# A change to a kernel

A Trainium2 kernel in raw Bass. Each change is traced through the code before it is run; then its result is given, and at the end why.

## The inputs

From the reference program:

~~~python
D_MODEL = 1024
BATCH = 1
SEQ = 512
DEPTH = 1
GLA_HEADS = 4
GLA_DK = 128
GLA_DV = 256
GLA_GATE_RANK = 16
GLA_TAU = 16.0
GLA_CHUNK = 64
NSA_HEADS = 8
NSA_GROUPS = 2
NSA_REP = NSA_HEADS // NSA_GROUPS
NSA_DH = 64
NSA_CMP_LEN = 32
NSA_CMP_STRIDE = 16
NSA_SLC_LEN = 64
NSA_N_SEL = 16
NSA_WINDOW = 512
NSA_Q_BLOCK = 128
D_FF = 2816
RMS_EPS = 1e-6
NEG = -1e30
GLA_QK_W = GLA_HEADS * GLA_DK
GLA_V_W = GLA_HEADS * GLA_DV
NSA_Q_W = NSA_HEADS * NSA_DH
NSA_KV_W = NSA_GROUPS * NSA_DH
NSA_GATE_W = NSA_HEADS * 3
IN_SPLITS = (GLA_QK_W, GLA_QK_W, GLA_V_W, GLA_V_W, GLA_GATE_RANK,
             NSA_Q_W, NSA_KV_W, NSA_KV_W, NSA_KV_W, NSA_KV_W, NSA_KV_W, NSA_KV_W,
             NSA_GATE_W, D_MODEL, D_MODEL)
IN_WIDTH = 4 * GLA_QK_W // 2 + 2 * GLA_V_W + GLA_GATE_RANK + NSA_Q_W + 6 * NSA_KV_W + NSA_GATE_W + 2 * D_MODEL
GRID_W = 64
D_MIX = D_MODEL
D_CONV = D_MIX // 2
D_ATTN = D_MIX - D_CONV
HEAD_DIM = 64
N_HEADS = D_ATTN // HEAD_DIM
CONV_WIDTH = 31
def setup_inputs(seed=0):
    out = dict(first_inputs(seed))
    for name, value in second_inputs(seed + 1).items():
        if name != "x":
            out[name + "_2"] = value
    return out
def setup_inputs(seed=0):
    import zlib
    import numpy as np
    out = dict(_drawn_inputs(seed))
    spreads = {}
    factors = {'nsa_cmp_pe_k': 8.0,
     'norm1_g_2': 8.0,
     'q_norm_g_2': 8.0,
     'k_norm_g_2': 8.0,
     'rpb_2': 8.0,
     'dw_bias_2': 20.001,
     'conv_ln_g_2': 29.197,
     'conv_ln_b_2': 31.276,
     'norm2_g_2': 5.865}
    for name, (base, spread) in spreads.items():
        noise = np.random.default_rng([zlib.crc32(name.encode()), seed]).standard_normal(out[name].shape)
        drawn = base * np.exp(spread * noise) if base else spread * noise
        out[name] = jnp.asarray(drawn.astype(out[name].dtype))
    for name, factor in factors.items():
        out[name] = (out[name] * factor).astype(out[name].dtype)
    return out
~~~

## The kernel

This version passes the check below. Parts that the changes do not touch are left out, as marked.

~~~python
from contextlib import ExitStack
import numpy as np
import concourse.bass as bass
from concourse import mybir
ALU = mybir.AluOpType
ACT = mybir.ActivationFunctionType
F32 = mybir.dt.float32
F32R = mybir.dt.float32r
I32 = mybir.dt.int32
AX = mybir.AxisListType
P = 128
S = 512
TT = S // P
D = 1024
KD = D // P
FF = 2816
KF = FF // P
EPS = 1e-6
NEG = -1e30
GH, DK, DV, RANK, TAU, CH = 4, 128, 256, 16, 16.0, 64
NCH = S // CH
NH, NG, DH = 8, 2, 64
NR = NH // NG
CL, CST = 32, 16
NCMP = (S - CL) // CST + 1
NCP = 32
GATE_ROW = 32
GW, GR, NAC = 64, 8, 16
NACH = 16
QC = 16
KC = 32
TAPS = 31
HP = TAPS // 2
# ... lines 34 to 41 stand in the diff
CB = 8
CW = CB * P
NBANK = 4
class Phase:
    def __init__(self, name, nt, k, c0, t0, b0):
        self.name, self.nt, self.k, self.c0, self.t0, self.b0 = name, nt, k, c0, t0, b0
# ... lines 48 to 51 left out
        self.nc4 = len(self.starts4)
# ... lines 53 to 58 left out
    def last_chunk(self, tile):
        return self.chunk_of(tile, self.k - 1)[0] + 1
# ... lines 61 to 67 left out
PH, NCHUNK, NTILE, NBLOCK = plan()
# ... lines 69 to 116 left out
def two_blocks_kernel(nc, A):
    with ExitStack() as ctx:
        def sb(name, shape, dt=F32, scope=ctx):
            return scope.enter_context(nc.sbuf_tensor(name, shape, dt))
        sems = {}
        def sem(name):
            if name not in sems:
                sems[name] = ctx.enter_context(nc.semaphore(name))
            return sems[name]
        xT = sb("xT", [P, KD, S])
# ... lines 127 to 129 left out
        aH = sb("aH", [P, KD, S], F32R)
        aL = sb("aL", [P, KD, S], F32R)
# ... lines 132 to 136 left out
        nr = sb("nr", [P, S])
# ... lines 138 to 140 left out
        pj = sb("pj", [P, 35, S], F32, sc1)
        kcT = sb("kcT", [P, NCP], F32, sc1)
        vcS = sb("vcS", [NG * NCP, P], F32, sc1)
# ... lines 144 to 146 left out
        hid = sb("hid", [P, 2, NCMP], F32, sc1)
        w2k = sb("w2k", [P, DH], F32, sc1)
        w2v = sb("w2v", [P, DH], F32, sc1)
        wa2 = sb("wa2", [RANK, GH * DK], F32, sc1)
# ... lines 151 to 155 left out
        xs = pj[:, 27:35, :].rearrange("p a s -> p (a s)").rearrange("p (t d) -> p t d", t=TT)
        with ExitStack() as gla:
            bT = sb("bT", [P, GH, S], F32, gla)
# ... lines 159 to 163 left out
            attnT = sb("attnT", [P, TT, P], F32, gla)
# ... lines 165 to 187 left out
        with ExitStack() as ffn:
            fH = sb("fH", [P, KF, S], F32R, ffn)
            fL = sb("fL", [P, KF, S], F32R, ffn)
            z2T = sb("z2T", [P, KD, S], F32, ffn)
        with ExitStack() as sc2:
# ... lines 193 to 196 left out
            bt = sb("bt", [P, NH, GR, BM], F32, sc2)
# ... lines 198 to 201 left out
            s2, p2 = sp2[:, 0:3], sp2[:, 3:6]
            vst = sp2[:, 0:TT]
            pT2 = sb("pT2", [P, 2, GR * KC], F32, sc2)
            nm2 = sb("nm2", [P, 16], F32, sc2)
            rs2 = sb("rs2", [P, 16], F32, sc2)
            spread = sb("spread", [NACH, NACH * DH], F32, sc2)
            o2 = nt_[:].rearrange("p (i d) -> p i d", i=TT)
        with ExitStack() as last:
            os_ = sb("os_", [P, TT, D], F32, last)
        B = [ctx.enter_context(nc.psum_tensor(f"bank{i}", [P, S], F32)) for i in range(8)]
        def cst(name):
            at, w = CT_AT[name]
            return ct[:, at:at + w]
        def vec(name, i=0):
            return pv[:, PV_AT[name] + i:PV_AT[name] + i + 1]
        ident, ones = cst("ident"), cst("ones")
        biasg = [cst("bias0"), cst("bias1")]
        biasc = cst("biasc").rearrange("p (i g n) -> p i g n", g=NG, n=NCP)
        maskc = cst("maskc").rearrange("p (i g n) -> p i g n", g=NG, n=NCP)
        maskn = cst("maskn").rearrange("p (i c) -> p i c", c=KC)
        GROUPS = [(g, br, i) for g in range(NG) for br in range(2) for i in range(TT)]
        NST = len(GROUPS)
        NSQ = NST + 1
        STEPS2 = [(pp, hf, i) for pp in range(2) for hf in range(2) for i in range(TT)]
        NS2 = len(STEPS2)
# ... lines 227 to 232 stand in the diff
        MBANK = (1, 7)
# ... lines 234 to 240 stand in the diff
                sp.dma_start(raw[:, c_slot, :], A["w"][:, bass.ds(block0 * P, CW)])\
                    .then_inc(sem(f"w_landed{c_slot}"), 16)
            for p in PH.values():
                n4 = p.nt // 4
                if p.c0 == 0:
                    for j in range(4):
                        load(j % 2, j - 1 if j >= 2 else None, p.starts4[j])
                with sp.Fori(1 if p.c0 == 0 else 0, n4) as it:
                    for j in range(p.nc4):
                        load((p.c0 + j) % 2, it * p.nc4 + (p.c0 + j - 1), it * p.blocks4 + (p.b0 + p.starts4[j]))
# ... lines 251 to 260 stand in the diff
                pool.wait_ge(sem("w_hi"), n)
                pool.tensor_tensor(wL[:, c_slot, :], raw[:, c_slot, :], wH[:, c_slot, :].bitcast(F32),
                                   ALU.subtract).then_inc(sem("w_lo"), 1)
            def lows(c0, c1):
                with pool.Fori(0, (c1 - c0) // 2) as it:
                    for j in range(2):
                        low((c0 + j) % 2, it * 2 + (c0 + j + 1))
                if (c1 - c0) % 2:
                    low((c1 - 1) % 2, c1)
            def add_residual(name):
                for kt in range(KD):
                    pool.wait_ge(sem(name + "_mul"), kt + 1)
                    pool.tensor_tensor(xT[:, kt, :], xT[:, kt, :], tmp[:, kt % 2, :], ALU.add).then_inc(sem(name), 1)
# ... lines 274 to 298 left out
            pool.wait_ge(sem("gla_fin"), 2 * GH)
# ... lines 300 to 305 left out
            pool.memset(bt[:], 0.0).then_inc(sem("bt_zero"), 1)
# ... lines 307 to 321 left out
            pool.wait_ge(sem("bt_landed"), 16 * QC)
# ... lines 323 to 332 left out
        def _(act):
            act.dma_start(ct[:], A["ct"]).then_inc(sem("ct_landed"), 16)
            act.dma_start(pv[:], A["pv"]).then_inc(sem("pv_landed"), 16)
            act.dma_start(wa2[:], A["wa2"]).then_inc(sem("small_landed"), 16)
# ... lines 337 to 340 left out
            for name, dst in (("w2k", w2k), ("w2v", w2v)):
                for g in range(NG):
                    act.dma_start(dst[g * DH:(g + 1) * DH], A[name]).then_inc(sem("small_landed"), 16)
            act.preload_act_table_set("natural_log_exp_and_others")
            def high(c_slot, landed, used):
                act.wait_ge(sem(f"w_landed{c_slot}"), landed)
                if used is not None:
                    act.wait_ge(sem("chunk_done"), used)
                act.activation(wH[:, c_slot, :], raw[:, c_slot, :], ACT.Copy).then_inc(sem("w_hi"), 1)
            def ahead(p, j, it=0, last=False):
                if last and p.c0 + p.nc4 * (p.nt // 4 - 1) + j + 2 >= NCHUNK:
                    act.wait_ge(sem("chunk_done"), it * p.nc4 + (p.c0 + j + 1))
                    return
                s = (p.c0 + j) % 2
                n = (p.c0 + j) // 2 + 2
                act.wait_ge(sem(f"w_landed{s}"), it * (p.nc4 * 8) + 16 * n)
                act.wait_ge(sem("chunk_done"), it * p.nc4 + (p.c0 + j + 1))
                act.activation(wH[:, s, :], raw[:, s, :], ACT.Copy).then_inc(sem("w_hi"), 1)
            def ahead_beside(p, j, it, per):
                s = (p.c0 + j) % 2
                act.wait_ge(sem(f"w_landed{s}"), it * (per * 8) + 16 * ((p.c0 + j) // 2 + 2))
                act.wait_ge(sem("chunk_done"), it * per + (p.c0 + j + 1))
                act.activation(wH[:, s, :], raw[:, s, :], ACT.Copy).then_inc(sem("w_hi"), 1)
            def gemm(p, evict=None, mid=None):
                def body(it, tiles, base, last=False, mid=None):
                    q = 0
                    for t in range(tiles):
                        while q < p.last_chunk(t):
                            ahead(p, base * p.nc4 // 4 + q, it, last)
                            q += 1
                        if mid is not None and t == 1:
                            mid()
                        if evict is not None:
                            evict(it, base + t)
                n4 = p.nt // 4
                if mid is not None:
                    body(0, 4, 0, mid=mid)
                    with act.Fori(1, n4) as it:
                        body(it, 4, 0)
                elif p.name == PHASES[-1][0]:
                    with act.Fori(0, n4 - 1) as it:
                        body(it, 4, 0)
                    body(n4 - 1, 4, 0, True)
                else:
                    with act.Fori(0, n4) as it:
                        body(it, 4, 0)
                if p.nt % 4:
                    body(0, p.nt % 4, n4 * 4)
# ... lines 389 to 394 left out
            def rsqrt(n, rows=P, r=nr):
                act.wait_ge(sem("nx_ready"), n)
                act.activation(r[0:rows, :], nx[0:rows, :], ACT.Ln).then_inc(sem("ln_ready"), 1)
                act.wait_ge(sem("ln_ready"), n)
                act.activation(r[0:rows, :], r[0:rows, :], ACT.Exp, scale=-0.5).then_inc(sem("nr_ready"), 1)
            def high_of_x(use, gain, ready=None, norm=None):
                for kt in range(KD):
                    if ready is not None:
                        act.wait_ge(sem(ready), kt + 1)
                    act.activation(aH[:, kt, :], xT[:, kt, :], ACT.Copy, scale=vec(gain, kt))\
                        .then_inc(sem(use + "_hi"), 1)
                for kt in range(KD if norm is not None else 0):
                    square(norm * KD + kt, lambda: xT[:, kt, :])
            high(0, 16, None)
# ... lines 409 to 432 stand in the diff
                act.wait_ge(sem("gla_head"), h + 1)
                act.activation(qe[:], bh, ACT.Exp, scale=1 / TAU).then_inc(sem("gla_exp"), 1)
                act.activation(ke[:], bh, ACT.Exp, scale=-1 / TAU).then_inc(sem("gla_exp"), 1)
                act.activation(dec[:], bT[:, bass.ds(h, 1), CH - 1::CH], ACT.Exp, scale=1 / TAU)\
                    .then_inc(sem("gla_exp"), 1)
                act.activation(tmp[:], pj[:, bass.ds(h * 2 + GV, 2), :], ACT.Copy).then_inc(sem("gla_v"), 1)
# ... lines 439 to 452 left out
            act.wait_ge(sem("gla_head"), GH + 1)
            act.activation(pj[:, GRR:GRR + KD, :], pj[:, GRR:GRR + KD, :], ACT.Silu).then_inc(sem("r_silu"), 1)
            act.preload_act_table_set("natural_log_exp_and_others")
            act.activation(rs4, bT[:], ACT.Ln).then_inc(sem("gla_rs"), 1)
            act.wait_ge(sem("gla_rs"), 1)
            act.activation(rs4, rs4, ACT.Exp, scale=-0.5).then_inc(sem("gla_rs"), 1)
            with act.Fori(0, NR) as r:
# ... lines 460 to 476 left out
                act.activation(pj[:, bass.ds(r + NQ, 1), :], B[4][:].unsqueeze(1), ACT.Copy).then_inc(sem("nsa_out"), 1)
            act.wait_ge(sem("gla_fin"), 2 * GH)
            for kt in range(KD):
                act.activation(aH[:, kt, :], pj[:, GRR + kt, :], ACT.Copy).then_inc(sem("og_hi"), 1)
            def gate(dst, tiles):
                act.wait_ge(sem("bank_free"), NBANK + PH["mgn"].t0 + tiles)
                act.activation(dst, dst, ACT.Sigmoid).then_inc(sem("gates_mix"), 1)
            gate(sg, KD)
            def gate_and_split():
                gate(sgn, 2 * KD)
                for kt in range(KD // 2):
                    act.activation(onH[:, kt, :], pj[:, NQ + kt, :], ACT.Copy).then_inc(sem("on_hi"), 1)
            gemm(PH["pg"], mid=gate_and_split)
            def high_mix(it, t):
                act.wait_ge(sem("bank_free"), it * 4 + (NBANK + PH["pn"].t0 + t + 1))
# ... lines 492 to 494 left out
            def square_of(p, u, src):
                def after(it, t):
                    square(u * KD + t, lambda: src[:, bass.ds(it * 4 + t, 1), :].rearrange("p o s -> p (o s)"), it,
                           (sem("bank_free"), it * 4 + (NBANK + p.t0 + t + 1)))
# ... lines 499 to 528 left out
            rsqrt(4)
            high_of_x("h3", "g_norm1", "res2", 4)
            p = PH["in2"]
            for t in range(8):
                ahead(p, t)
                if t == 1:
                    rsqrt(5)
# ... lines 536 to 546 stand in the diff
                .then_inc(sem("conv_mul"), 1)
            def taps(it, t, n):
                for u in range(t, t + n):
                    act.wait_ge(sem("conv_add"), it * 6 + u)
                    act.sem_inc(sem("act_held"), 1)
                    act.activation(tmp[:, u % 2, :], up[:, 3, bass.ds(it * 6 + u, S)], ACT.Copy,
                                   scale=pv[:, bass.ds(it * 6 + (w + u), 1)]).then_inc(sem("conv_mul"), 1)
            with act.Fori(0, 4) as it:
                for j in range(2):
                    ahead_beside(p, 8 + j, it, 2)
                    taps(it, 1 + 3 * j, 3)
                    act.wait_ge(sem("bank_free"), it * 2 + (NBANK + p.t0 + 9 + j))
# ... lines 559 to 562 left out
            def spread_values(j):
                act.wait_ge(sem("bank_free"), NBANK + p.t0 + 17 + j)
                if j:
                    act.wait_ge(sem("na_VT"), j)
                for i in range(TT):
                    act.activation(vst[:, i, :].rearrange("p (r c) -> p r c", r=GR),
                                   pk[:, 16 + j, :].rearrange("p (r c) -> p r c", r=GR)[:, :, KEY_BASE[i]:KEY_BASE[i] + KC],
                                   ACT.Copy).then_inc(sem("na_vst"), 1)
            def values(j):
                act.wait_ge(sem("na_VT"), j + 1)
                for b in range(2):
                    act.activation(VS[:, 2 * b:2 * b + 2, :, j * P:(j + 1) * P],
# ... lines 575 to 580 stand in the diff
            taps(0, 29, 2)
            values(0)
            spread_values(1)
            ahead(p, 18)
            values(1)
            act.preload_act_table_set("natural_log_exp_and_others")
            rsqrt(6, NACH, ssum)
# ... lines 588 to 593 left out
            with act.Fori(0, 2) as it:
                def queries_keys(pp):
                    act.activation(q2[:, pp, :].rearrange("p (i r c) -> p i r c", i=TT, r=GR),
                                   pk[:, bass.ds(it * 2 + (pp + 8), 1), :].rearrange("p o (r i c) -> p (o i) r c", r=GR, i=TT),
                                   ACT.Copy, scale=DH ** -0.5).then_inc(sem("na_qk"), 1)
# ... lines 599 to 629 left out
            for j in range(4):
                act.wait_ge(sem("conv_silu"), j + 1)
                act.activation(aH[:, j, :], yT[:, j, :], ACT.Copy).then_inc(sem("conv_hi"), 1)
            n4 = 6 * KD + 4
            gemm(PH["out2c"], lambda it, t: square(n4 + t, lambda: xT[:, bass.ds(it * 4 + t, 1), :].rearrange("p o s -> p (o s)"), it,
                                                   (sem("bank_free"), it * 4 + (NBANK + PH["out2c"].t0 + t + 1))))
# ... lines 636 to 646 stand in the diff
                for t in range(tiles):
                    if mid is not None and t == 2:
                        mid()
                    pe.wait_ge(sem("bank_free"), it * 4 + (p.t0 + base + t + 1))
                    bank = B[(p.t0 + base + t) % NBANK]
                    for k in range(p.k):
                        q, b = p.chunk_of(t, k)
                        q += base * p.nc4 // 4
                        s = (p.c0 + q) % 2
                        if b == 0:
                            pe.wait_ge(sem("w_lo"), it * p.nc4 + (p.c0 + q + 1))
                        if first is not None and t == 0:
                            pe.wait_ge(sem(first), k + 1)
                        hi, lo = wH[:, s, b * P:(b + 1) * P], wL[:, s, b * P:(b + 1) * P]
                        pe.matmul(bank[:], hi, H[:, k, :], start=(k == 0), stop=False)
                        pe.matmul(bank[:], hi, L[:, k, :], start=False, stop=False)
                        mm = pe.matmul(bank[:], lo, H[:, k, :], start=False, stop=(k == p.k - 1))
                        if b == CB - 1 or k == p.k - 1 and p.k != CB // 2:
                            mm.then_inc(sem("chunk_done"), 1)
            def gemm(p, H=aH, L=aL, first=None, mid=None):
                n4 = p.nt // 4
                if first is not None:
                    tile_products(p, 0, 0, 4, H, L, first, mid)
                with pe.Fori(0 if first is None else 1, n4) as it:
                    tile_products(p, it, 0, 4, H, L)
                if p.nt % 4:
                    tile_products(p, 0, n4 * 4, p.nt % 4, H, L)
            def beside(p, it, per, banks, units, ago):
                for u in units:
# ... lines 676 to 678 left out
                    if k == 0:
                        pe.wait_ge(sem("bank_free"), it * per + (NBANK + p.t0 + t - ago))
                        pe.wait_ge(sem("w_lo"), it * per + (p.c0 + t + 1))
                    hi, lo = wH[:, s, k * P:(k + 1) * P], wL[:, s, k * P:(k + 1) * P]
                    pe.matmul(bank[:], hi, aH[:, k, :], start=(k == 0), stop=False)
                    pe.matmul(bank[:], hi, aL[:, k, :], start=False, stop=False)
                    mm = pe.matmul(bank[:], lo, aH[:, k, :], start=False, stop=(k == KD - 1))
                    if k == KD - 1:
                        mm.then_inc(sem("chunk_done"), 1)
            def total(used, bank):
# ... lines 689 to 708 stand in the diff
                for l in range(CL):
                    for g in range(NG):
                        r = slice(g * DH, (g + 1) * DH)
# ... lines 712 to 728 stand in the diff
                pe.wait_ge(sem("gla_head"), h + 1)
                pe.wait_ge(sem("gla_v"), h + 1)
                for t in range(TT):
                    for e in range(2):
                        mm = pe.transpose(B[t // 2][:, (t % 2) * DV + e * P:(t % 2) * DV + (e + 1) * P],
                                          tmp[:, e, t * P:(t + 1) * P], ident)
                mm.then_inc(sem("gla_vT"), 1)
                at = [0]
                def gate_products():
                    n = R_UNITS[at[0]]
                    first = sum(R_UNITS[:at[0]])
# ... lines 740 to 742 left out
                pe.wait_ge(sem("gla_qk"), h * 3 + 3)
# ... lines 744 to 775 left out
            pe.wait_ge(sem("gla_head"), GH + 1)
            kT = (pj[:, KST, :], pj[:, KWT, :])
            vv = (vsS, vwS)
            with pe.Fori(0, NR) as r:
# ... lines 780 to 792 left out
                for k in range(NSQ + 2):
                    if k < NST:
                        g, br, i = GROUPS[k]
                        row = slice(g * DH, (g + 1) * DH)
                        if k < NG:
                            pe.wait_ge(sem("cmp_read"), r * NG + k + 1)
# ... lines 799 to 840 left out
            pe.wait_ge(sem("bank_free"), NBANK + PH["pg"].t0)
# ... lines 842 to 881 left out
            pe.wait_ge(sem("spread_landed"), 16)
# ... lines 883 to 887 left out
            pe.wait_ge(sem("bank_free"), NBANK + PH["out2n"].t0)
# ... lines 889 to 933 left out
                pe.wait_ge(sem("ln_add"), 3)
                pe.matmul(B[4][:], ones, ssum[:], start=True, stop=True).then_inc(sem("sum_ready"), 1)
            tile_products(p, 0, 0, 4, aH[:, KD // 2:], aL[:, KD // 2:], None, total_channels)
            tile_products(p, 0, 4, 4, aH[:, KD // 2:], aL[:, KD // 2:], None, lambda: total(6 * KD + 4, B[5]))
# ... lines 938 to 951 stand in the diff
            def link(ins):
                chain[0] += 1
                ins.then_inc(sem("dve_link"), 1)
                dve.wait_ge(sem("dve_link"), chain[0])
            dve.memset(nr[:, 0:1], 0.0).then_inc(sem("bank_free"), NBANK)
# ... lines 957 to 969 left out
            def add_square(n, it=0):
                dve.wait_ge(sem("sq_ready"), it * 4 + (n + 1))
                dve.wait_ge(sem("sq_used"), it * 4 + n)
                dve.tensor_tensor(ssum[:], ssum[:], sq[:, n % 2, :], ALU.add).then_inc(sem("sq_used"), 1)
            def norm(sums, n, bank):
                dve.wait_ge(sem("sum_ready"), sums)
                dve.tensor_scalar(nx[:], bank[:], 1.0 / D, EPS, ALU.mult, ALU.add).then_inc(sem("nx_ready"), 1)
# ... lines 977 to 986 left out
            def evict(p, write, groups=None):
                def body(it, base, tiles):
                    for t in range(tiles):
                        dve.wait_ge(sem("chunk_done"), it * p.nc4 + (p.c0 + base * p.nc4 // 4 + p.last_chunk(t)))
                        write(it, base + t, B[(p.t0 + base + t) % NBANK])
                n4 = p.nt // 4 if groups is None else groups
                with dve.Fori(0, n4) as it:
                    body(it, 0, 4)
                if groups is None and p.nt % 4:
                    body(0, n4 * 4, p.nt % 4)
            def normed_to(dst):
                def write(it, t, bank):
                    dve.tensor_tensor(dst[:, bass.ds(it * 4 + t, 1), :], bank[:].unsqueeze(1), nr[:].unsqueeze(1), ALU.mult)\
                        .then_inc(sem("bank_free"), 1)
                return write
            def copy_and_square(dst, u):
                def write(it, t, bank):
                    dve.tensor_scalar(dst[:, bass.ds(it * 4 + t, 1), :], bank[:], 1.0, None, ALU.mult).then_inc(sem("bank_free"), 1)
                    add_square(u * KD + t, it)
                return write
# ... lines 1007 to 1013 stand in the diff
            clear_sum(0)
# ... lines 1015 to 1045 stand in the diff
                dve.wait_ge(sem("chunk_done"), it * per + (p.c0 + t + 1))
                dve.tensor_tensor(pj[:, bass.ds(it * per + (first + t), 1), :], bank[:].unsqueeze(1), nr[:].unsqueeze(1), ALU.mult)\
                    .then_inc(sem("bank_free"), 1)
            def gate_tile(h, t):
                beside(PH["r"], h, 2, t, B[3], GRR)
            with dve.Fori(0, GH) as h:
                bh = bT[:, bass.ds(h, 1), :].rearrange("p o (n c) -> p (o n) c", c=CH)
# ... lines 1053 to 1057 left out
                    .then_inc(sem("gla_qk"), 1)
                dve.tensor_tensor(ke[:], pj[:, bass.ds(h + GK, 1), :], ke[:], ALU.mult).then_inc(sem("gla_qk"), 1)
                dve.wait_ge(sem("gla_exp"), h * 4 + 4)
                dve.tensor_tensor(kd[:], pj[:, bass.ds(h + GK, 1), :], kd[:], ALU.mult).then_inc(sem("gla_qk"), 1)
# ... lines 1062 to 1076 left out
                dve.wait_ge(sem("gla_qk"), h * 3 + 3)
                dve.tensor_scalar(pj[:, bass.ds(h + GQ, 1), :], B[0][:].unsqueeze(1), vec("gla_g", 0), None, ALU.mult)
                dve.tensor_scalar(pj[:, bass.ds(h + GK, 1), :], B[1][:].unsqueeze(1), vec("gla_g", 1), None, ALU.mult).then_inc(sem("gla_raw"), 1)
# ... lines 1080 to 1083 left out
            dve.wait_ge(sem("gla_head"), GH + 1)
            dve.wait_ge(sem("gates_ready"), 1)
            gview = gates[:].rearrange("p i (g r b) -> p r b i g", g=NG, r=NR)
            with dve.Fori(0, NR) as r:
                for g in range(NG):
                    dve.wait_ge(sem("cmp_s"), r * NG + g + 1)
                    dve.tensor_tensor(scS[:, :, g, :], B[2 + g][:, 0:TT * NCP].rearrange("p (i n) -> p i n", n=NCP),
                                      biasc[:, :, g, :], ALU.add).then_inc(sem("cmp_read"), 1)
                for k in range(NSQ + 1):
# ... lines 1093 to 1102 left out
                    if k == 0:
                        dve.wait_ge(sem("cmp_read"), r * NG + NG)
# ... lines 1105 to 1108 left out
                    if k == 2:
                        dve.wait_ge(sem("cmp_exp"), r + 1)
                        dve.tensor_reduce(rsum[:, 2], scS[:], AX.X, ALU.add).then_inc(sem("cmp_dve"), 1)
# ... lines 1112 to 1145 left out
                dve.tensor_tensor(oav, oav, otv, ALU.add).then_inc(sem("nsa_dve"), 1)
# ... lines 1147 to 1150 left out
                dve.tensor_tensor(oav, oav, otv, ALU.add).then_inc(sem("nsa_acc"), 1)
                dve.wait_ge(sem("gla_fin"), 2 * GH)
# ... lines 1153 to 1155 left out
            def times_gate(it, t, bank):
                s_ = sg[:, bass.ds(it * 4 + t, 1), :]
                dve.tensor_tensor(s_, bank[:], s_, ALU.mult).then_inc(sem("bank_free"), 1)
# ... lines 1159 to 1164 left out
            def add_gated(it, t, bank):
                dve.wait_ge(sem("bank_free"), it * 4 + (NBANK + PH["pn"].t0 + t - 1))
# ... lines 1167 to 1170 left out
                dve.tensor_tensor(s_, s_, tmp[:, t % 2, :].unsqueeze(1), ALU.add).then_inc(sem("bank_free"), 1)
# ... lines 1172 to 1174 left out
            dve.wait_ge(sem("bank_free"), NBANK + PH["pn"].t0)
# ... lines 1176 to 1197 left out
                        dve.wait_ge(sem("chunk_done"), it * 4 + (p.c0 + 2 * j + 1))
                        dve.wait_ge(sem(tag + "_fL"), it * 2 + (j + 1))
                        dve.tensor_tensor(sq[:, j, :], B[(p.t0 + 2 * j) % NBANK][:], nr[:], ALU.mult)\
                            .then_inc(sem("bank_free"), 1)
                        dve.wait_ge(sem("bank_free"), it * 4 + (NBANK + p.t0 + 2 * j + 1))
                        dve.sem_inc(sem(tag + "_gate"), 1)
                        dve.wait_ge(sem("chunk_done"), it * 4 + (p.c0 + 2 * j + 2))
                        dve.tensor_tensor(tmp[:, j, :], B[(p.t0 + 2 * j + 1) % NBANK][:], nr[:], ALU.mult)\
                            .then_inc(sem("bank_free"), 1)
                        dve.wait_ge(sem("bank_free"), it * 4 + (NBANK + p.t0 + 2 * j + 2))
# ... lines 1208 to 1234 left out
            def taps(it, t0, n):
                for t in range(t0, t0 + n):
                    for j in range(3):
                        w = PV_AT["dw"] + j * TAPS
                        dve.wait_ge(sem("conv_step"), it * 18 + (3 * (t - 1) + j + 1))
                        dve.scalar_tensor_tensor(yT[:, j, :], up[:, j, bass.ds(it * 6 + t, S)],
                                                 pv[:, bass.ds(it * 6 + (w + t), 1)], yT[:, j, :],
                                                 ALU.mult, ALU.add).then_inc(sem("conv_step"), 1)
            p = PH["in2"]
            def out_of_psum(it, t, bank):
                dve.wait_ge(sem("chunk_done"), it * 2 + (p.c0 + t + 1))
                dve.tensor_tensor(pk[:, bass.ds(it * 2 + t, 1), :], bank[:].unsqueeze(1), nr[:].unsqueeze(1), ALU.mult)\
                    .then_inc(sem("bank_free"), 1)
            with dve.Fori(0, 2) as two:
                for j in range(4):
                    dve.wait_ge(sem("chunk_done"), two * 4 + (p.c0 + 8 + j + 1))
                    dve.tensor_tensor(pk[:, bass.ds(two * 4 + (8 + j), 1), :], B[(p.t0 + j) % NBANK][:].unsqueeze(1),
                                      nr[:].unsqueeze(1), ALU.mult).then_inc(sem("bank_free"), 1)
                    for t in range(1 + 3 * j, 4 + 3 * j):
                        for c in range(3):
                            w = PV_AT["dw"] + c * TAPS
                            dve.wait_ge(sem("conv_step"), two * 36 + (3 * (t - 1) + c + 1))
                            dve.scalar_tensor_tensor(yT[:, c, :], up[:, c, bass.ds(two * 12 + t, S)],
                                                     pv[:, bass.ds(two * 12 + (w + t), 1)], yT[:, c, :],
                                                     ALU.mult, ALU.add).then_inc(sem("conv_step"), 1)
# ... lines 1260 to 1263 left out
            dve.tensor_scalar(nx[0:NACH, :], B[4][0:NACH, :], 1.0 / DH, EPS, ALU.mult, ALU.add).then_inc(sem("nx_ready"), 1)
# ... lines 1265 to 1315 left out
            for j in range(1, 4):
                if j > 1:
                    dve.wait_ge(sem("ln_add"), j - 1)
                dve.tensor_tensor(ssum[:], yT[:, 0, :] if j == 1 else ssum[:], yT[:, j, :], ALU.add).then_inc(sem("ln_add"), 1)
            def add_to_x(it, t, bank):
                x_ = xT[:, bass.ds(it * 4 + t, 1), :]
                dve.tensor_tensor(x_, bank[:].unsqueeze(1), x_, ALU.add).then_inc(sem("bank_free"), 1)
# ... lines 1323 to 1326 left out
            def attention_part(t):
                dve.wait_ge(sem("chunk_done"), p.c0 + t // 2 + 1)
                dve.tensor_tensor(xT[:, t, :], B[(p.t0 + t) % NBANK][:], xT[:, t, :], ALU.add).then_inc(sem("bank_free"), 1)
# ... lines 1330 to 1343 left out
            dve.tensor_scalar(nx[:], B[5][:], 1.0 / S, EPS, ALU.mult, ALU.add).then_inc(sem("nx_ready"), 1)
            newton(7)
            dve.wait_ge(sem("ln_cen"), 4)
            for j in range(4):
                dve.tensor_tensor(yT[:, j, :], yT[:, j, :], nr[:], ALU.mult).then_inc(sem("conv_val"), 1)
# ... lines 1349 to 1351 left out
            clear_sum(7)
            dve.wait_ge(sem("bank_free"), NBANK + PH["out2c"].t0)
            evict(PH["out2c"], add_and_square)
            for kt in range(KD):
# ... lines 1356 to 1366 stand in the diff
    def blocks(w):
        k, n = w.shape[0] // P, w.shape[1] // P
        return w.reshape(k, P, n, P).transpose(1, 2, 0, 3).reshape(P, -1)
    w = f["w_in"]
    z = np.zeros((D, P), np.float32)
    gw = 3 * NH
    at = np.cumsum([0, GH * DK, GH * DK, GH * DV, GH * DV, RANK, NH * DH] + 6 * [NG * DH] + [gw, D, D])
    sec = [w[:, at[i]:at[i + 1]] for i in range(len(at) - 1)]
# ... lines 1375 to 1381 stand in the diff
    stream = np.concatenate(
        [blocks(a) for a in (in1, sec[13], sec[14], f["w_proj_gla"], pn, f["w_out"],
                             pairs(f["w_ffn_gate"], f["w_ffn_up"]), f["w_ffn_down"],
                             f["w_in_2"], f["w_out_2"][D // 2:], f["w_out_2"][:D // 2], pairs(f["w_gate_2"], f["w_up_2"]), f["w_down_2"])]
        + [np.zeros((P, CW), np.float32)], 1)
# ... lines 1387 to 1417 left out
~~~

## The check

Each version is built for the chip and then run in the instruction-level simulator with its race detector on. The run must end, and the outputs must be finite and agree with the reference within bounds. A version can fail by a data race, a semaphore race, a deadlock, NaN or inf, wrong values, a read of memory that it has not written, or a refusal by the build. The simulator fills memory that was never written with NaN and refuses most reads of bytes that still belong to an earlier tile.

## Change 1, to the kernel above

~~~diff
--- before.py
+++ after.py
@@ -34,8 +34,9 @@
 BM = 2 * KC - QC
 RB_R, RB_C = 2 * GR - 1, 2 * NAC - 1
 KEY_BASE = [min(max(QC * i - NAC // 2, 0), GW - KC) for i in range(4)]
-GV, GQ, GK, MISC, NQ = 0, 8, 12, 16, 17
-KCT, VCT, VST, VWT, KST, KWT, GRR = 21, 22, 23, 24, 25, 26, 27
+GV, GQ, GK, MISC = 0, 8, 12, 16
+KCT, VCT, VST, VWT, KST, KWT, NQ, GRR = 17, 18, 19, 20, 21, 22, 23, 27
+IN1_EARLY, IN1_FIRST = 12, 15
 PHASES = [("in1", GRR, KD), ("r", KD, KD), ("mgn", 2 * KD, KD), ("pg", KD, KD), ("pn", KD, KD // 2),
           ("out1", KD, KD), ("gu1", 2 * KF, KD), ("dn1", KD, KF),
           ("in2", 20, KD), ("out2n", KD, KD // 2), ("out2c", KD, KD // 2), ("gu2", 2 * KF, KD), ("dn2", KD, KF)]
@@ -227,6 +228,10 @@
         def upd_bank(c):
             half = (c // 2) % 2
             return (B[6], B[7], B[4], B[2])[2 * (c // 4) + c % 2][:, half * DV:(half + 1) * DV]
+        OUT_AFTER = [[t] + ([3 + t] if t else []) for t in range(4)] + [[KD - 1]]
+        OUT_ORDER = [kt for a in OUT_AFTER for kt in a]
+        OUT_BANK = {kt: 4 + n % 4 for n, kt in enumerate(OUT_ORDER)}
+        ALPHA_BANK = (4, 5, 4, 6)
         R_UNITS = (4, 4, 5, 3)
         M_START, M_STEP, M_END = 3, (2, 2, 1, 1), 5
         M_OUT = (3, 9, 14)
@@ -234,7 +239,8 @@
         block = ctx.enter_context(nc.Block())
         @block.sync
         def _(sp):
-            sp.dma_start(xs, A["x"].rearrange("(t p) d -> p t d", p=P)).then_inc(sem("x_landed"), 16)
+            for t in range(TT):
+                sp.dma_start(xs[:, t, :], A["x"][t * P:(t + 1) * P, :]).then_inc(sem(f"x_landed{t}"), 16)
             def load(c_slot, c_wait, block0):
                 if c_wait is not None:
                     sp.wait_ge(sem("w_lo"), c_wait)
@@ -251,10 +257,11 @@
                 for j in range(p.nt % 4):
                     c = n4 * 4 + j
                     load((p.c0 + c) % 2, p.c0 + c - 1, p.b0 + c * CB)
-            sp.wait_ge(sem("out_even"), KD // 2)
-            sp.wait_ge(sem("out_odd"), KD // 2)
-            sp.dma_start(A["out"].rearrange("(t p) d -> p t d", p=P), os_[:]).then_inc(sem("stored"), 16)
-            sp.wait_ge(sem("stored"), 16)
+            for kt in OUT_ORDER:
+                sp.wait_ge(sem("out_odd" if kt % 2 else "out_even"), kt // 2 + 1)
+                c = slice(kt * P, (kt + 1) * P)
+                sp.dma_start(A["out"].rearrange("(t p) d -> p t d", p=P)[:, :, c], os_[:, :, c]).then_inc(sem("stored"), 16)
+            sp.wait_ge(sem("stored"), 16 * KD)
         @block.gpsimd
         def _(pool):
             def low(c_slot, n):
@@ -409,24 +416,43 @@
             high(1, 16, None)
             act.wait_ge(sem("pv_landed"), 16)
             high_of_x("h1", "g_mix_pre", "xT_ready", 0)
-            gemm(PH["in1"], mid=lambda: rsqrt(1))
+            def group(p, base, tiles=4):
+                for q in range(tiles * p.nc4 // 4):
+                    ahead(p, base * p.nc4 // 4 + q)
+            p = PH["in1"]
+            ahead(p, 0)
+            ahead(p, 1)
+            rsqrt(1)
+            ahead(p, 2)
+            ahead(p, 3)
+            with act.Fori(1, 3) as it:
+                for j in range(4):
+                    ahead(p, j, it)
             act.wait_ge(sem("gate_T"), 1)
             act.activation(gates[:], B[6][:].rearrange("p (t c) -> p t c", t=TT)[:, :, GATE_ROW:GATE_ROW + 3 * NH],
                            ACT.Sigmoid).then_inc(sem("gates_ready"), 1)
+            group(p, 12)
             act.wait_ge(sem("cmp_hid"), 1)
             for i in range(2):
                 act.activation(hid[:, i, :], B[7][:, i * 64:i * 64 + NCMP], ACT.Silu).then_inc(sem("hid_ready"), 1)
             act.preload_act_table_set("natural_log_exp_and_others")
-            act.wait_ge(sem("alpha_z"), GH)
-            for h in range(GH):
+            def log_gate(h):
+                act.wait_ge(sem("alpha_z"), h + 1)
                 if h >= 2:
                     act.wait_ge(sem("b_ready"), h - 1)
                 lnb = tmp[:, h % 2, :]
-                act.activation(lnb, B[h][:], ACT.Abs, bias=vec("b_alpha", h)).then_inc(sem("la_act"), 1)
+                act.activation(lnb, B[ALPHA_BANK[h]][:], ACT.Abs, bias=vec("b_alpha", h)).then_inc(sem("la_act"), 1)
                 act.wait_ge(sem("la_act"), 3 * h + 1)
                 act.activation(lnb, lnb, ACT.Exp, scale=-1.0).then_inc(sem("la_act"), 1)
                 act.wait_ge(sem("la_act"), 3 * h + 2)
                 act.activation(lnb, lnb, ACT.Ln, bias=1.0).then_inc(sem("la_act"), 1)
+            log_gate(0)
+            log_gate(1)
+            group(p, 16)
+            group(p, 20)
+            log_gate(2)
+            log_gate(3)
+            group(p, 24, 3)
             act.wait_ge(sem("b_ready"), GH)
             with act.Fori(0, GH) as h:
                 bh = bT[:, bass.ds(h, 1), :]
@@ -536,11 +562,6 @@
             act.wait_ge(sem("bank_free"), NBANK + p.t0 + 8)
             for j in range(4):
                 act.activation(pk[:, 4 + j, :], pk[:, 4 + j, :], ACT.Sigmoid).then_inc(sem("glu_sig"), 1)
-            act.wait_ge(sem("bt_zero"), 1)
-            for c in range(QC):
-                act.dma_start(bt[c::QC, :, :, c + 1:c + 1 + RB_C].rearrange("p h r c -> p (h r) c"), A["rpb"])\
-                    .then_inc(sem("bt_landed"), 16)
-            act.dma_start(spread[:], A["spread"]).then_inc(sem("spread_landed"), 16)
             w = PV_AT["dw"] + 3 * TAPS
             act.wait_ge(sem("conv_in"), 4)
             act.activation(yT[:, 3, :], up[:, 3, 0:S], ACT.Identity, scale=pv[:, w:w + 1], bias=vec("dw_bias", 3))\
@@ -575,6 +596,11 @@
                                    B[6 + b][:].rearrange("p (i v d) -> p i v d", i=2, v=2), ACT.Copy).then_inc(sem("na_VS"), 1)
             ahead(p, 16)
             taps(0, 25, 2)
+            act.wait_ge(sem("bt_zero"), 1)
+            for c in range(QC):
+                act.dma_start(bt[c::QC, :, :, c + 1:c + 1 + RB_C].rearrange("p h r c -> p (h r) c"), A["rpb"])\
+                    .then_inc(sem("bt_landed"), 16)
+            act.dma_start(spread[:], A["spread"]).then_inc(sem("spread_landed"), 16)
             ahead(p, 17)
             taps(0, 27, 2)
             spread_values(0)
@@ -636,11 +662,21 @@
             act.preload_act_table_set("natural_log_exp_and_others")
             high_of_x("h4", "g_norm2")
             swiglu(PH["gu2"], "ff2", 8)
-            gemm(PH["dn2"])
-            for kt in range(0, KD, 2):
-                act.wait_ge(sem("outT"), kt + 1)
-                act.activation(os_[:, :, kt * P:(kt + 1) * P], B[4 + kt % 4][:].rearrange("p (t d) -> p t d", t=TT), ACT.Copy)\
-                    .then_inc(sem("out_even"), 1)
+            p = PH["dn2"]
+            def token_major(kts):
+                for kt in kts:
+                    if kt % 2 == 0:
+                        act.wait_ge(sem("outT"), OUT_ORDER.index(kt) + 1)
+                        act.activation(os_[:, :, kt * P:(kt + 1) * P], B[OUT_BANK[kt]][:].rearrange("p (t d) -> p t d", t=TT),
+                                       ACT.Copy).then_inc(sem("out_even"), 1)
+            with act.Fori(0, 1) as it:
+                for j in range(p.nc4):
+                    ahead(p, j, it)
+            for t in range(4):
+                for q in range(3):
+                    ahead(p, 3 * t + q, 1, True)
+                token_major(OUT_AFTER[t])
+            token_major(OUT_AFTER[4])
         @block.tensor
         def _(pe):
             def tile_products(p, it, base, tiles, H, L, first=None, mid=None):
@@ -689,20 +725,24 @@
                 pe.wait_ge(sem("sq_used"), used)
                 pe.matmul(bank[:], ones, ssum[:], start=True, stop=True).then_inc(sem("sum_ready"), 1)
             pe.wait_ge(sem("ct_landed"), 16)
-            pe.wait_ge(sem("x_landed"), 16)
-            for kt in range(KD):
-                if kt >= 4:
-                    pe.wait_ge(sem("xT_ready"), kt - 3)
-                for t in range(TT):
-                    mm = pe.transpose(B[4 + kt % 4][:, t * P:(t + 1) * P], xs[:, t, kt * P:(kt + 1) * P], ident)
-                mm.then_inc(sem("xT_psum"), 1)
-            pe.wait_ge(sem("xT_ready"), KD)
-            gemm(PH["in1"], first="h1_lo", mid=lambda: total(KD, B[4]))
-            pe.wait_ge(sem("bank_free"), NBANK + PH["r"].t0)
+            for t in range(TT):
+                pe.wait_ge(sem(f"x_landed{t}"), 16)
+                for kt in range(KD):
+                    mm = pe.transpose(B[kt][:, t * P:(t + 1) * P], xs[:, t, kt * P:(kt + 1) * P], ident)
+                    if t == TT - 1:
+                        mm.then_inc(sem("xT_psum"), 1)
+            p = PH["in1"]
+            def group(g, tiles=4, **kw):
+                tile_products(p, 0, 4 * g, tiles, aH, aL, **kw)
+            group(0, first="h1_lo", mid=lambda: total(KD, B[4]))
+            with pe.Fori(1, 3) as it:
+                tile_products(p, it, 0, 4, aH, aL)
+            pe.wait_ge(sem("bank_free"), NBANK + p.t0 + 8)
             for tile, bank, name in ((VST, B[4], "v_T"), (VWT, B[5], "v_T"), (MISC, B[6], "gate_T")):
                 for t in range(TT):
                     mm = pe.transpose(bank[:, t * P:(t + 1) * P], pj[:, tile, t * P:(t + 1) * P], ident)
                 mm.then_inc(sem(name), 1)
+            group(3)
             pe.wait_ge(sem("small_landed"), 16 * 9)
             pe.wait_ge(sem("kin_ready"), 4)
             for i, w1 in enumerate((w1k, w1v)):
@@ -712,17 +752,27 @@
                         mm = pe.matmul(B[7][r, i * 64:i * 64 + NCMP], w1[r, l, :], kin[i][r, l, :],
                                        start=(l == 0), stop=(l == CL - 1))
             mm.then_inc(sem("cmp_hid"), 1)
-            for h in range(GH):
-                pe.matmul(B[h][:], wa2[:, h * DK:(h + 1) * DK], pj[0:RANK, MISC, :], start=True, stop=True)\
+            def log_gate(h):
+                pe.matmul(B[ALPHA_BANK[h]][:], wa2[:, h * DK:(h + 1) * DK], pj[0:RANK, MISC, :], start=True, stop=True)\
                     .then_inc(sem("alpha_z"), 1)
+            pe.wait_ge(sem("v_S"), 2)
+            log_gate(0)
+            log_gate(1)
+            group(4)
             pe.wait_ge(sem("hid_ready"), 2)
-            pe.wait_ge(sem("v_S"), 2)
+            pe.wait_ge(sem("gates_ready"), 1)
+            pe.wait_ge(sem("b_ready"), 2)
             for g in range(NG):
                 r = slice(g * DH, (g + 1) * DH)
-                pe.matmul(B[4][r, 0:NCMP], w2k[r, :], hid[r, 0, :], start=True, stop=True)
-                mm = pe.matmul(B[5 + g][0:NCMP, 0:DH], hid[r, 1, :], w2v[r, :], start=True, stop=True)
+                pe.matmul(B[6][r, 0:NCMP], w2k[r, :], hid[r, 0, :], start=True, stop=True)
+                mm = pe.matmul(B[(7, 5)[g]][0:NCMP, 0:DH], hid[r, 1, :], w2v[r, :], start=True, stop=True)
             mm.then_inc(sem("cmp_kv"), 1)
+            group(5)
+            log_gate(2)
             pe.wait_ge(sem("cmp_out"), 1 + NG)
+            log_gate(3)
+            group(6, 3)
+            pe.wait_ge(sem("bank_free"), NBANK + PH["r"].t0)
             pe.wait_ge(sem("b_ready"), GH)
             pe.wait_ge(sem("attn_zero"), 1)
             with pe.Fori(0, GH) as h:
@@ -938,14 +988,23 @@
             gemm(PH["out2c"], first="conv_lo")
             gemm(PH["gu2"], first="h4_lo", mid=lambda: total(7 * KD + 4, B[4]))
             pe.wait_ge(sem("ff2_fL"), KF + 2)
-            gemm(PH["dn2"], fH, fL)
-            for kt in range(KD):
-                pe.wait_ge(sem("bank_free"), NBANK + PH["dn2"].t0 + kt + 1)
-                if kt >= 4:
-                    pe.wait_ge(sem("out_odd" if kt % 2 else "out_even"), kt // 2 - 1)
-                for t in range(TT):
-                    mm = pe.transpose(B[4 + kt % 4][:, t * P:(t + 1) * P], xT[:, kt, t * P:(t + 1) * P], ident)
-                mm.then_inc(sem("outT"), 1)
+            p = PH["dn2"]
+            with pe.Fori(0, 1) as it:
+                tile_products(p, it, 0, 4, fH, fL)
+            def token_major(kts):
+                for kt in kts:
+                    n = OUT_ORDER.index(kt)
+                    pe.wait_ge(sem("bank_free"), NBANK + p.t0 + kt + 1)
+                    if n >= 4:
+                        before = OUT_ORDER[n - 4]
+                        pe.wait_ge(sem("out_odd" if before % 2 else "out_even"), before // 2 + 1)
+                    for t in range(TT):
+                        mm = pe.transpose(B[OUT_BANK[kt]][:, t * P:(t + 1) * P], xT[:, kt, t * P:(t + 1) * P], ident)
+                    mm.then_inc(sem("outT"), 1)
+            for t in range(4):
+                tile_products(p, 0, 4 + t, 1, fH, fL)
+                token_major(OUT_AFTER[t])
+            token_major(OUT_AFTER[4])
         @block.vector
         def _(dve):
             chain = [0]
@@ -1007,7 +1066,7 @@
             dve.wait_ge(sem("pv_landed"), 16)
             for kt in range(KD):
                 dve.wait_ge(sem("xT_psum"), kt + 1)
-                dve.tensor_copy(xT[:, kt, :], B[4 + kt % 4][:]).then_inc(sem("xT_ready"), 1)
+                dve.tensor_copy(xT[:, kt, :], B[kt][:]).then_inc(sem("xT_ready"), 1)
                 if kt:
                     low_of_x("h1", "g_mix_pre", kt - 1)
             low_of_x("h1", "g_mix_pre", KD - 1)
@@ -1015,31 +1074,51 @@
             for kt in range(KD):
                 add_square(kt)
             norm(1, 1, B[4])
-            evict(PH["in1"], normed_to(pj))
-            dve.wait_ge(sem("bank_free"), NBANK + PH["r"].t0)
+            p = PH["in1"]
+            def group(g, tiles=4):
+                for t in range(4 * g, 4 * g + tiles):
+                    dve.wait_ge(sem("chunk_done"), p.c0 + t + 1)
+                    slot = t + IN1_FIRST if t < IN1_EARLY else t - IN1_EARLY
+                    dve.tensor_tensor(pj[:, slot, :], B[(p.t0 + t) % NBANK][:], nr[:], ALU.mult)\
+                        .then_inc(sem("bank_free"), 1)
+            with dve.Fori(0, 2) as it:
+                for t in range(4):
+                    dve.wait_ge(sem("chunk_done"), it * 4 + (p.c0 + t + 1))
+                    dve.tensor_tensor(pj[:, bass.ds(it * 4 + (IN1_FIRST + t), 1), :], B[(p.t0 + t) % NBANK][:].unsqueeze(1),
+                                      nr[:].unsqueeze(1), ALU.mult).then_inc(sem("bank_free"), 1)
+            dve.wait_ge(sem("bank_free"), NBANK + p.t0 + 8)
             for i, (tile, pe_name) in enumerate(((KCT, "pe_k"), (VCT, "pe_v"))):
                 for a in range(CL // CST):
                     src = pj[:, tile, a * CST:a * CST + NCMP * CST].rearrange("p (n b) -> p b n", b=CST)
                     pos = pv[:, PV_AT[pe_name] + a * CST:PV_AT[pe_name] + (a + 1) * CST].unsqueeze(2)\
                         .to_broadcast([P, CST, NCMP])
                     dve.tensor_tensor(kin[i][:, a * CST:(a + 1) * CST, :], src, pos, ALU.add).then_inc(sem("kin_ready"), 1)
+            group(2)
             dve.wait_ge(sem("v_T"), 2)
             dve.tensor_copy(vsS[:], B[4][:].rearrange("p (t c) -> p t c", t=TT)).then_inc(sem("v_S"), 1)
             dve.tensor_copy(vwS[:], B[5][:].rearrange("p (t c) -> p t c", t=TT)).then_inc(sem("v_S"), 1)
-            dve.wait_ge(sem("cmp_kv"), 1)
-            link(dve.memset(kcT[:], 0.0))
-            link(dve.memset(vcS[:], 0.0))
-            dve.tensor_copy(kcT[:, 0:NCMP], B[4][:, 0:NCMP]).then_inc(sem("cmp_out"), 1)
-            for g in range(NG):
-                dve.tensor_copy(vcS[g * NCP:g * NCP + NCMP, g * DH:(g + 1) * DH], B[5 + g][0:NCMP, 0:DH])\
-                    .then_inc(sem("cmp_out"), 1)
-            dve.memset(attnT[:], 0.0).then_inc(sem("attn_zero"), 1)
-            for h in range(GH):
+            group(3)
+            def log_gate(h):
                 dve.wait_ge(sem("la_act"), 3 * h + 3)
-                link(dve.tensor_scalar(bT[:, h, :], B[h][:], vec("b_alpha", h), 0.0, ALU.add, ALU.min))
+                link(dve.tensor_scalar(bT[:, h, :], B[ALPHA_BANK[h]][:], vec("b_alpha", h), 0.0, ALU.add, ALU.min))
                 link(dve.tensor_tensor(bT[:, h, :], bT[:, h, :], tmp[:, h % 2, :], ALU.subtract))
                 dve.tensor_tensor_scan(bT[:, h, :], cst("reset"), bT[:, h, :], 0.0, ALU.mult, ALU.add)\
                     .then_inc(sem("b_ready"), 1)
+            log_gate(0)
+            log_gate(1)
+            dve.memset(attnT[:], 0.0).then_inc(sem("attn_zero"), 1)
+            group(4)
+            link(dve.memset(kcT[:], 0.0))
+            link(dve.memset(vcS[:], 0.0))
+            dve.wait_ge(sem("cmp_kv"), 1)
+            dve.tensor_copy(kcT[:, 0:NCMP], B[6][:, 0:NCMP]).then_inc(sem("cmp_out"), 1)
+            for g in range(NG):
+                dve.tensor_copy(vcS[g * NCP:g * NCP + NCMP, g * DH:(g + 1) * DH], B[(7, 5)[g]][0:NCMP, 0:DH])\
+                    .then_inc(sem("cmp_out"), 1)
+            group(5)
+            log_gate(2)
+            log_gate(3)
+            group(6, 3)
             dve.wait_ge(sem("b_ready"), GH)
             dve.wait_ge(sem("attn_zero"), 1)
             def beside(p, it, per, t, bank, first):
@@ -1356,11 +1435,19 @@
                 low_of_x("h4", "g_norm2", kt)
             norm(8, 8, B[4])
             swiglu(PH["gu2"], "ff2")
-            evict(PH["dn2"], add_to_x)
-            for kt in range(1, KD, 2):
-                dve.wait_ge(sem("outT"), kt + 1)
-                dve.tensor_copy(os_[:, :, kt * P:(kt + 1) * P], B[4 + kt % 4][:].rearrange("p (t d) -> p t d", t=TT))\
-                    .then_inc(sem("out_odd"), 1)
+            p = PH["dn2"]
+            def token_major(kts):
+                for kt in kts:
+                    if kt % 2:
+                        dve.wait_ge(sem("outT"), OUT_ORDER.index(kt) + 1)
+                        dve.tensor_copy(os_[:, :, kt * P:(kt + 1) * P], B[OUT_BANK[kt]][:].rearrange("p (t d) -> p t d", t=TT))\
+                            .then_inc(sem("out_odd"), 1)
+            for t in range(KD):
+                dve.wait_ge(sem("chunk_done"), p.c0 + (t // 4) * p.nc4 + p.last_chunk(t % 4))
+                dve.tensor_tensor(xT[:, t, :], B[(p.t0 + t) % NBANK][:], xT[:, t, :], ALU.add).then_inc(sem("bank_free"), 1)
+                if t >= 4:
+                    token_major(OUT_AFTER[t - 4])
+            token_major(OUT_AFTER[4])
 def lay_out(inputs):
     f = {k: np.asarray(v) for k, v in inputs.items()}
     f = {k: (v[0] if k != "x" else v[0]) for k, v in f.items()}
@@ -1375,7 +1462,8 @@
     misc = np.concatenate([sec[4], z[:, :GATE_ROW - RANK], sec[12], z[:, :P - GATE_ROW - gw]], 1)
     nq = sec[5].reshape(D, NG, NR, DH).transpose(0, 2, 1, 3).reshape(D, NH * DH)
     k_c, v_c, k_s, v_s, k_w, v_w = sec[6:12]
-    in1 = np.concatenate([sec[2], sec[0], sec[1], misc, nq, k_c, v_c, v_s, v_w, k_s, k_w, sec[3]], 1)
+    in1 = np.concatenate([sec[2], sec[0], sec[1], misc, k_c, v_c, v_s, v_w, k_s, k_w, nq], 1)
+    in1 = np.concatenate([in1[:, IN1_FIRST * P:], in1[:, :IN1_FIRST * P], sec[3]], 1)
     pn = f["w_proj_nsa"].reshape(NG, NR, DH, D).transpose(1, 0, 2, 3).reshape(NH * DH, D)
     def pairs(g, u):
         return np.stack([g.reshape(D, KF, P), u.reshape(D, KF, P)], 2).reshape(D, 2 * FF)
~~~

### Trace

1. Hunks in order.
 - Slot constants: `NQ` moves to 23, `KCT..KWT` to 17..22; `IN1_EARLY` 12 and `IN1_FIRST` 15 are new.
 - Tables `OUT_AFTER`, `OUT_ORDER`, `OUT_BANK`, `ALPHA_BANK`.
 - SP: four loads of x on `x_landed0..3`; eight stores of `os_` on `stored`.
 - ACT: in1 split into groups, `log_gate` between them; the `bt` and `spread` DMAs move later; the dn2 tail interleaves `token_major`.
 - PE: x transposes into B[0..7]; in1 groups with transposes and small products between; dn2 tail interleaved.
 - DVE: matching evictions, `log_gate`, dn2 evictions with `token_major`.
 - Host: in1 columns reordered.

2. Slots. The in1 columns are 8 V, 4 q, 4 k, misc, six kv tiles and 4 nq, 27 in all. The host then puts slots 15..26 first, and 0..14 after. DVE writes `t + IN1_FIRST` for t < 12, otherwise `t - 12`: t=0 gives 15, t=11 gives 26, t=12 gives 0, t=26 gives 14. After eight tiles, slots 15..22 exist, covering MISC 16 and KCT..KWT. `sec[3]` still follows. The layout closes.

3. x transposes into B[0..3], which are GEMM banks. `pe.wait_ge(sem("xT_ready"), KD)` is removed. Can in1 tile 0 overwrite B[0] before DVE copies it? Tile 0 waits `h1_lo` at 1..8, one per k. `low_of_x` is left out, but ACT's `high_of_x("h1", ..., "xT_ready", 0)` waits for each `xT_ready`, and the low parts need the high parts. By k=7 all eight copies have finished, so tiles 1..3 and `total` into B[4] are behind them. This closes as far as printed.

4. in1 chunk flow. One chunk makes one tile. ACT's `ahead(j)` supplies chunk j+2 after `chunk_done` j+1. ACT runs 0..11, `gate_T`, 12..15, `cmp_hid`, two log gates, 16..23, two log gates, 24..26. PE needs chunk 13 for tile 13 (`ahead(11)`), chunk 17 for tile 17 (`ahead(15)`), chunk 25 for tile 25 (`ahead(23)`). PE issues both first log gates before group 4, so ACT is not held by tile 18. `log_gate(3)` needs `cmp_out` 3, and DVE reaches it after group 4. No cycle appears.

5. Small-product banks. B[4] and B[5] hold v until `v_S` 2, then alphas 0 and 1. `b_ready` 2 precedes the cmp product in B[5] and alpha 2 in B[4]. B[6] is freed by `gates_ready`, then by `cmp_out` 3 before alpha 3. B[7] is freed by `hid_ready` 2. These close.

6. The removed `dve.wait_ge(sem("bank_free"), NBANK + PH["r"].t0)`. Group 6 evicts slots 12..14 after `log_gate(3)`, so `b_ready` 4 no longer covers them. DVE later reads slot `h + GK` = 12 into `ke`. The Trainium skill's VectorE page says that a same-engine read after write is not made safe by the drain. The first lines of that loop and the origin of `gla_head` are left out, so an ordering wait there cannot be excluded. It remains a possible race.

7. `bt` DMAs move later on ACT. Pool waits `bt_landed`, and the issuing ACT instructions follow `taps(0, 25, 2)`. `bt_zero` is still waited for. What Pool does between is left out; no printed line shows a cycle.

8. dn2 chunk counts. With k=22, are `3 * t + q` up to 11 and `nc4` consistent? A tightly packed group would be 88 blocks, 11 chunks. The increment `b == CB - 1 or k == p.k - 1` ends a chunk at every tile end, so a tile takes 8+8+6 blocks, three chunks, and `nc4` is 12. Then the last two `ahead` calls wait c0+23 and c0+24, the total. PE base 4+t gives q from 12+3t. This closes.

9. dn2 output order is 0,1,4,2,5,3,6,7, banks 4,5,6,7,4,5,6,7. The even semaphore rises in order 0,4,2,6 while waits use `kt // 2 + 1`. For kt=7 the wait on before=2 is `out_even` 2, which 0 and 4 satisfy, though B[7] is read third. Is B[7] overwritten early? PE has already passed kt=6, which waited `out_even` 3. SP waits 3 for kt=4 and then 2 for kt=2, already met; for odd 5 it waits 3, then 3 waits 2. Every store is behind its copy. `stored` ends at 128. This closes.

10. Where `os_` lives. `os_ = sb("os_", [P, TT, D], F32, last)` is allocated in its own scope, after `with ExitStack() as ffn:` and `sc2` have ended. The persistent tensors are allocated before; `sc1` holds `pj` at 70 KiB, and `ffn` needs 44+44+16 = 104 KiB. With xT, aH, aL at 48 KiB and `pj`, those alone make 222 KiB, above the roughly 208 KiB usable, so `sc1` is not live beside `ffn`; these scopes reuse the same space. `fH` is first in `ffn`, `os_` first in `last`, so the 16 KiB of `os_` falls on the start of `fH`: its first eight k rows of 2 KiB.

11. Who still reads `fH` when `os_` is first written? Previously every `os_` copy waited for `outT`, issued after all of `gemm(PH["dn2"], fH, fL)`. Now PE runs tile 4, transposes kt=0, increments `outT` to 1, then goes to tile 5 with `tile_products(p, 0, 5, 1, fH, fL)`, reading `fH[:, 0, :]` onward. ACT waits only `outT` 1 and writes `os_[:, :, 0:128]`. That is bytes 0..511 of each of four 4 KiB runs, inside `fH` k rows 0, 2, 4 and 6. Nothing makes ACT wait for tiles 5..7, and PE does not wait for ACT before them. DVE's kt=1 copy, at `outT` 2, similarly meets tile 6.

12. Could another wait save it? The next ACT `ahead` calls follow the copy, and PE's `bank_free` waits concern DVE evictions. `out_even` is first waited for at kt=5, after tile 6. So the write and the reads of tile 5 are unordered, and tiles 5..7 may also take output values as operands.

13. Weighing: the bank and semaphore orders close; the missing DVE wait of step 6 is possible and earlier in the program, but lines are hidden. The `os_` over `fH` overlap follows from the printed scopes and is present on every schedule. Both point to the same class, a data race found by the detector, with wrong values behind it.

Verdict before the run: it fails with a data race (chance of passing: 9 in 100).

### Result

The version failed with a data race.

~~~text
RaceCondition: Single-core race (core 0)
READ(pj) without proper synchronization with prior op WRITE(pj) which is DVE instruction #79, but this READ is only synchronized with DVE instructions through #78.
Prior Instruction I-7753 : DVE TensorTensor wait:S[chunk_done]>=25 out=[dt.float32@pj_set+6144:[[17920, 128], [1, 512]]] in=[dt.float32@bank0_set:[[512, 128], [1, 512]], dt.float32@nr_set:[[512, 128], [1, 512]]] op=AluOpType.mult  update:S[bank_free]++1
Current Instruction I-7792 : DVE TensorTensor out=[dt.float32@ke_set:[[512, 128], [1, 512]]] in=[dt.float32@pj_set:R[DVE_tmp_7799][[17920, 128], [1, 512]], dt.float32@ke_set:[[512, 128], [1, 512]]] op=AluOpType.mult  update:S[gla_qk]++1
~~~

## Trying a fix

Step 6 found it: `pj_set+6144` is slot 12, DVE #79 its eviction at t=24, and I-7792 the `ke` product, covered only through #78. Restore the removed `bank_free` wait after `group(6, 3)`. Steps 10 and 11 likely hide a second race; `z2T`'s bytes keep `os_` off `fH`.

~~~diff
--- before.py
+++ after.py
@@ -208,6 +208,5 @@
             spread = sb("spread", [NACH, NACH * DH], F32, sc2)
             o2 = nt_[:].rearrange("p (i d) -> p i d", i=TT)
-        with ExitStack() as last:
-            os_ = sb("os_", [P, TT, D], F32, last)
+        os_ = z2T[:].rearrange("p k s -> p (k s)").rearrange("p (t d) -> p t d", t=TT)
         B = [ctx.enter_context(nc.psum_tensor(f"bank{i}", [P, S], F32)) for i in range(8)]
         def cst(name):
@@ -1120,4 +1119,5 @@
             log_gate(3)
             group(6, 3)
+            dve.wait_ge(sem("bank_free"), NBANK + PH["r"].t0)
             dve.wait_ge(sem("b_ready"), GH)
             dve.wait_ge(sem("attn_zero"), 1)
~~~

The restored wait counts four initial increments and all 27 in1 evictions, so slots 12 to 14 are complete before the GLA loop. `z2T` and `os_` both take 16 KiB per partition, and `z2T` lies beside `fH` and `fL` in one scope, so early output copies leave dn2 operands alone. The remaining risk is a left-out use of `z2T` during the second block, or a hidden race around the moved `bt` DMAs. A pass is more likely than not. Chance of passing: 77 in 100.

The patched version passed the check.

The run confirms that the patched version passes; it was not run on a chip. The restored wait cures the reported fault and keeps the new order of `log_gate` and the in1 groups. Moving `os_` into `z2T` keeps the early output copies and gives up only the separate `os_` tensor. No run tested that hunk alone, and the overlap it removes rests on scope lines partly left out, so it is not proven.

## Why change 1 failed

The deciding rule is the race detector's: a DVE read of bytes that an earlier DVE instruction wrote needs a wait that covers that instruction, or an explicit drain between them. Before the change, the `bank_free` wait after the whole in1 eviction protected these lines.

Harm on a chip is unclear. The VectorE page of the Trainium skill measured stale reads between consecutive DVE operations, and one intervening operation removed them; here at least two later evictions stand between.

The trace in hindsight. The verdict had the right class but was reached mainly by another cause: step 11, `os_` over `fH`. The reported pair is step 6, which the trace ranked only as "a possible race" because the start of the gate loop and the origin of `gla_head` are left out. The message settles that doubt: nothing there ordered the read after the write.

Step 11 is too broad where it says that PE does not wait for ACT before tiles 5..7. By the chunk counts of step 8, chunk 17, which tile 5 needs from k = 16, comes from `ahead(p, 3, 1, True)`, which ACT issues after its kt = 0 copy. That copy is therefore unordered only with the earlier reads of tile 5, which include rows 0, 2, 4 and 6. Tiles 6 and 7 start after it and, if `os_` lies on `fH`, would read the overwritten rows. Step 6's slots 12..14, step 9's order and `stored` total of 128, and step 10's 222 KiB recount correctly.

Step 10 rests on scope lines partly left out, so step 13 is too sure where it says that the overlap follows from the printed scopes. Step 8 rests on `chunk_of` and `starts4`, which are not printed. No message reports a race on `os_`; the one message names the earlier pair, so a second race stays inferred. In the patched version `os_` lies in `z2T`, a separate tensor from `fH` in the same scope, so the overlap is absent.

To carry over. When a change interleaves evictions with other work and drops the wait that followed them, check that each later same-engine read still comes after an explicit drain or a wait that covers the eviction that wrote its bytes (on an increment of that eviction, of a later compute instruction of that engine, or of an engine that has itself waited for one of these), not only after a wait for work now issued before that eviction.
